# A change to a kernel

A Trainium2 kernel in Tile for eight cores. Each change is traced through the code before it is run; then its result is given, and at the end why.

## The inputs

From the reference program:

~~~python
D_MODEL = 2048
BATCH = 1
SEQ = 1024
DEPTH = 1
D_MIX = D_MODEL
D_CONV = D_MIX // 2
CONV_GROUPS = 8
CONV_WIDTH = 31
D_SSD = D_MIX - D_CONV
SSD_HEAD_DIM = 64
SSD_HEADS = D_SSD // SSD_HEAD_DIM
SSD_GROUPS = 2
SSD_STATE = 128
SSD_CONV_WIDTH = 4
SSD_CHUNK = 128
SSD_XBC = D_SSD + 2 * SSD_GROUPS * SSD_STATE
D_IN_TOTAL = 2 * D_CONV + D_SSD + SSD_XBC + SSD_HEADS
N_EXPERTS = 32
N_EXPERT_GROUPS = 8
EXPERTS_PER_GROUP = N_EXPERTS // N_EXPERT_GROUPS
TOP_K = 2
D_EXPERT = 512
MOE_BLOCK = 128
EPS = 1e-6
kernel_name = "hymba_conformer_ssd_grouped_moe_adaln"
_drawn_inputs = setup_float32
def setup_float32(seed: int = 0) -> dict:
    key = jax.random.key(0)
    ks = jax.random.split(key, 26)
    f32 = jnp.float32
    n = lambda k, s, sc: jax.random.normal(k, s, f32) * sc
    gn = SSD_GROUPS * SSD_STATE
    dt0 = jnp.exp(jax.random.uniform(ks[13], (DEPTH, SSD_HEADS), f32)
                  * (np.log(0.1) - np.log(1e-3)) + np.log(1e-3))
    return {
        "x": n(ks[0], (BATCH, SEQ, D_MODEL), 1.0),
        "c": n(ks[1], (BATCH, D_MODEL), 1.0),
        "w_mod": n(ks[2], (DEPTH, D_MODEL, 6 * D_MODEL), 0.5 * D_MODEL ** -0.5),
        "b_mod": n(ks[3], (DEPTH, 6 * D_MODEL), 0.02),
        "norm1_w": 1.0 + n(ks[4], (DEPTH, D_MODEL), 0.02),
        "w_in": n(ks[5], (DEPTH, D_MODEL, D_IN_TOTAL), D_MODEL ** -0.5),
        "conv_dw_w": n(ks[6], (DEPTH, CONV_WIDTH, D_CONV), CONV_WIDTH ** -0.5),
        "conv_dw_b": n(ks[7], (DEPTH, D_CONV), 0.02),
        "conv_ln_w": 1.0 + n(ks[8], (DEPTH, D_CONV), 0.02),
        "conv_ln_b": n(ks[9], (DEPTH, D_CONV), 0.02),
        "ssd_conv_w": n(ks[10], (DEPTH, SSD_CONV_WIDTH, SSD_XBC), SSD_CONV_WIDTH ** -0.5),
        "ssd_conv_b": n(ks[11], (DEPTH, SSD_XBC), 0.02),
        "a_log": jnp.log(jax.random.uniform(ks[12], (DEPTH, SSD_HEADS), f32, 1.0, 16.0)),
        "dt_bias": dt0 + jnp.log(-jnp.expm1(-dt0)),
        "d_skip": 1.0 + n(ks[14], (DEPTH, SSD_HEADS), 0.02),
        "ssd_norm_w": 1.0 + n(ks[15], (DEPTH, D_SSD), 0.02),
        "w_out": n(ks[16], (DEPTH, D_MIX, D_MODEL), D_MIX ** -0.5),
        "norm2_w": 1.0 + n(ks[17], (DEPTH, D_MODEL), 0.02),
        "w_router": n(ks[18], (D_MODEL, N_EXPERTS), D_MODEL ** -0.5),
        "router_bias": n(ks[19], (N_EXPERTS,), 0.01),
        "w_gate": n(ks[20], (DEPTH, N_EXPERTS, D_MODEL, D_EXPERT), D_MODEL ** -0.5),
        "w_up": n(ks[21], (DEPTH, N_EXPERTS, D_MODEL, D_EXPERT), D_MODEL ** -0.5),
        "w_down": n(ks[22], (DEPTH, N_EXPERTS, D_EXPERT, D_MODEL), D_EXPERT ** -0.5),
        "final_norm_w": 1.0 + n(ks[23], (D_MODEL,), 0.02),
    }
def setup_float32(seed=0):
    import zlib
    import numpy as np
    out = dict(_drawn_inputs(seed))
    spreads = {}
    factors = {'norm1_w': 3.723,
     'conv_dw_b': 13.842,
     'conv_ln_w': 21.635,
     'conv_ln_b': 23.286,
     'ssd_conv_b': 10.229,
     'd_skip': 51.264,
     'ssd_norm_w': 18.681,
     'final_norm_w': 8.13,
     'norm2_w': 4.422}
    for name, (base, spread) in spreads.items():
        noise = np.random.default_rng([zlib.crc32(name.encode()), seed]).standard_normal(out[name].shape)
        drawn = base * np.exp(spread * noise) if base else spread * noise
        out[name] = __import__('jax').numpy.asarray(drawn.astype(out[name].dtype))
    for name, factor in factors.items():
        out[name] = (out[name] * factor).astype(out[name].dtype)
    return out
def setup_inputs():
    return {k: jnp.asarray(v).astype(jnp.bfloat16) for k, v in setup_float32(0).items()}
~~~

## The kernel

This version passes the check below. Parts that the changes do not touch are left out, as marked.

~~~python
from contextlib import ExitStack
import concourse.bass as bass
from concourse import mybir
BF = mybir.dt.bfloat16
FP16 = mybir.dt.float16
F32 = mybir.dt.float32
I32 = mybir.dt.int32
U32 = mybir.dt.uint32
ALU = mybir.AluOpType
AF = mybir.ActivationFunctionType
AX = mybir.AxisListType
ENG = mybir.EngineType
GROUPS = [list(range(8))]
EPS = 1e-6
WS = 64.0
CAP = 512
SYNC = mybir.DependencyInfo(mybir.DependencyClass.Sync, mybir.DependencyReason.DATA)
NOSYNC = mybir.DependencyInfo(mybir.DependencyClass.NoSync, mybir.DependencyReason.DATA)
ALL8 = ("core_a", "core_b", "hbm")
def input_shard_spec():
    return {
        "conv_dw_w": (None, None, ALL8),
# ... lines 23 to 32 left out
def kernel(tc, ins, outs):
    nc = tc.nc
    mult, add, sub = ALU.mult, ALU.add, ALU.subtract
    es = ExitStack()
    cp = es.enter_context(tc.sbuf_pool(name="const", bufs=1))
    ident = cp.tile([128, 128], F32, name="ident")
# ... lines 39 to 41 left out
    identb = cp.tile([128, 128], BF, name="identb")
    nc.vector.tensor_copy(identb[:], ident[:])
    identh = cp.tile([128, 128], FP16, name="identh")
    nc.vector.tensor_copy(identh[:], ident[:])
    ones = cp.tile([128, 128], F32, name="ones")
    nc.vector.memset(ones[:], 1.0)
    onesb = cp.tile([128, 128], BF, name="onesb")
    nc.vector.memset(onesb[:], 1.0)
    upper = cp.tile([128, 128], F32, name="upper")
    nc.gpsimd.affine_select(out=upper[:], in_=ones[:], compare_op=ALU.is_ge, fill=0.0, base=0,
                            pattern=[[1, 128]], channel_multiplier=-1)
    maskadd = cp.tile([128, 128], F32, name="maskadd")
    nc.vector.tensor_scalar(maskadd[:], upper[:], 1.0, 1e30, sub, mult)
    upsb = cp.tile([128, 128], BF, name="upsb")
    nc.vector.tensor_tensor(upsb[:], upper[:], ident[:], sub)
    epst = cp.tile([128, 1], F32, name="epst")
    nc.vector.memset(epst[:], EPS)
    def rsqrt(out, in_, scale):
        nc.scalar.activation(out, in_, AF.Sqrt, bias=epst[:, 0:1], scale=scale)
        nc.vector.reciprocal(out, out)
    mp = es.enter_context(tc.sbuf_pool(name="mp", bufs=1))
    yb = mp.tile([128, 2, 8, 2, 128], BF, name="yb")
    ysq = mp.tile([128, 8, 128], F32, name="ysq")
    dg2 = mp.tile([128, 16, 128], FP16, name="dg2")
    rA = mp.tile([128, 8192], BF, name="rA")
    drp = es.enter_context(tc.tile_pool(name="drp", bufs=1, space=bass.MemoryType.DRAM))
# ... lines 68 to 71 left out
    prm = cp.tile([32, 128], BF, name="prm")
    prn = cp.tile([96, 128], BF, name="prn")
    bmr = cp.tile([96, 128], BF, name="bmr")
# ... lines 75 to 78 left out
    pT = cp.tile([128, 128], F32, name="pT")
    bmT = cp.tile([128, 96], F32, name="bmT")
    mod = cp.tile([128, 96], F32, name="mod")
    modmine = cp.tile([128, 12], F32, name="modmine")
    R = cp.tile([128, 1024], F32, name="R")
    modB = cp.tile([128, 8, 8], F32, name="modB")
    s1 = cp.tile([128, 16], F32, name="s1")
    shl = cp.tile([128, 16, 2], FP16, name="shl")
    chl = cp.tile([128, 16, 2], FP16, name="chl")
    hc = cp.tile([128, 4], BF, name="hc")
    dsk = cp.tile([128, 1], BF, name="dsk")
    dtbb = cp.tile([128, 1], BF, name="dtbb")
    dskf = cp.tile([128, 1], F32, name="dskf")
    wr = cp.tile([128, 16, 32], F32, name="wr")
    NDV, NPE = 27, 11
    dcv = cp.tile([128, NPE, 128], FP16, name="dcv")
    tap = cp.tile([128, 31], F32, name="tap")
    rbb = cp.tile([128, 32], BF, name="rbb")
    rbias = cp.tile([128, 32], F32, name="rbias")
    def small_params(q, pA):
# ... lines 99 to 116 left out
        wrb = pA.tile([128, 16, 32], BF, name="wrb")
# ... lines 118 to 121 left out
    def load(out, in_):
        i = nc.sync.dma_start(out=out, in_=in_)
        if len(chain) >= 3:
            tc.add_manual_dep(i.ins, chain[-3].name, SYNC, reason="bound on bulk loads in flight")
        chain.append(i.ins)
    def load_wo(t, pos, n, i):
        wv = ins["w_out"][0].rearrange("(k p) n -> p k n", p=128)
        v = t[:].rearrange("p (a k n) -> p a k n", a=2, k=8)[:, pos]
        for q in range(2):
            load(v[:, 4 * q:4 * q + 4, :], wv[:, 8 * i + 4 * q:8 * i + 4 * q + 4, n * 512:(n + 1) * 512])
        wos[n, i] = v
    def load_wgu(t, g):
        t = t[:].rearrange("p (i e k n) -> p i e k n", i=2, e=2, k=16)
        for i, nm in enumerate(("w_gate", "w_up")):
            for e in range(2):
                load(t[:, i, e, :, :], ins[nm][0, bass.ds(ex0 + (4 * g + e), 1)].rearrange("o (p k) n -> (o p) k n", p=128))
        return t
    def load_wd(t, g2_):
        t = t[:].rearrange("p (g i n) -> p g i n", g=2, i=2)
        for gg in range(2):
            for i in range(2):
                load(t[:, gg, i, :], ins["w_down"][0, bass.ds(ex0 + ((2 * g2_ + gg) * 4 + i), 1)].rearrange("o p n -> (o p) n"))
        return t
    def ring(pool):
        return pool.tile([128, 8192], BF, name="ring")
    es2 = ExitStack()
    lp = es2.enter_context(tc.sbuf_pool(name="long", bufs=1, side="right"))
    upad = lp.tile([128, 30 + 1024], F32, name="upad")
    zs = lp.tile([128, 1024], F32, name="zs")
    xsp = lp.tile([128, 3 + 1024], F32, name="xsp")
    bdp = lp.tile([66, 3 + 1024], F32, name="bdp")
    dta = lp.tile([128, 8, 2], F32, name="dta")
    for t, n in ((upad, 30), (xsp, 3), (bdp, 3)):
        nc.gpsimd.memset(t[:, 0:n], 0.0)
    dtr = lp.tile([128, 8, 2], F32, name="dtr")
    acc = [lp.tile([128, 1024 - 512 * i], F32, name=f"acc{i}") for i in range(2)]
    uh = lp.tile([128, 542], FP16, name="uh")
    ul = lp.tile([128, 542], FP16, name="ul")
    def short_conv(t, src, P, wcol, bcol, h):
        c = slice(512 * h, 512 * h + 512)
        nc.vector.tensor_scalar(t[:, c], src[:P, 512 * h:512 * h + 512], pT[:P, wcol:wcol + 1], pT[:P, bcol:bcol + 1],
                                mult, add)
        for j in range(1, 4):
            nc.vector.scalar_tensor_tensor(t[:, c], src[:P, 512 * h + j:512 * h + j + 512],
                                           pT[:P, wcol + j:wcol + j + 1], t[:, c], mult, add)
        nc.scalar.activation(t[:, c], t[:, c], AF.Silu)
    def conv_taps(hh):
        c = slice(hh * 512, hh * 512 + 512)
        for j in range(31):
# ... lines 171 to 181 left out
            else:
                up = lp.tile([128, 512], F32, name="up", bufs=2)
                nc.scalar.activation(up[:], u, AF.Copy, scale=tap[:, j:j + 1])
                nc.gpsimd.tensor_tensor(acc[1][:], up[:], acc[1][:], add)
    bcd = drp.tile([8 * 64, 1024], F32, name="bcd")
    esV = ExitStack()
    psV = esV.enter_context(tc.psum_pool(name="psV", bufs=1))
    bcs = lp.tile([64, 1024], F32, name="bcs")
    esP = ExitStack()
    pA = esP.enter_context(tc.sbuf_pool(name="pA", bufs=1))
    if True:
        xT = [rA[:].rearrange("p (k n) -> p k n", k=16), pA.tile([128, 16, 512], BF, name="xT1")[:]]
        NW = 592
        whi = pA.tile([128, 16, NW], FP16, name="whi")
        wlo = pA.tile([128, 16, NW], FP16, name="wlo")
        raws = []
        with tc.sbuf_pool(name="pA2", bufs=1, side="right") as pA2, tc.psum_pool(name="ps0", bufs=1) as ps0:
            tp = ps0.tile([128, 128], BF, name="tp", tag="m", bufs=1)
            nc.tensor.transpose(tp[:, :32], prm[:, :], identb[:32, :32])
            nc.vector.tensor_copy(pT[:, 0:32], tp[:, :32])
            cact = cp.tile([128, 16], F32, name="cact")
# ... lines 203 to 205 left out
            def matvec(pool, psm, ncol, colfn, base):
                nj = ncol // 128
                wm = ins["w_mod"][0].rearrange("(k p) n -> p k n", p=128)
                for i in range(4 * (ncol // 512)):
                    nk = 4 * 512 // ncol
                    st = pool.tile([128, nk, ncol], BF, name="stg", tag="stg", bufs=3)
# ... lines 212 to 218 left out
            ss = cp.tile([128, 8], F32, name="ss")
# ... lines 220 to 222 left out
            def x_load(t):
                xst[t] = pA2.tile([128, 2048], BF, name="stx", tag="stx", bufs=4)
                nc.sync.dma_start(out=xst[t][:], in_=xr[t])
            def x_transpose(t):
                for hf in range(2):
                    tpx = ps0.tile([128, 8, 128], BF, name="tpx", tag="tr", bufs=2)
                    for k in range(8):
                        kt = 8 * hf + k
                        nc.tensor.transpose(tpx[:, k, :], xst[t][:, kt * 128:(kt + 1) * 128], identb[:])
                    nc.vector.tensor_copy(xT[t // 4][:, 8 * hf:8 * hf + 8, (t % 4) * 128:(t % 4 + 1) * 128], tpx[:])
            def x_square(t):
                nc.scalar.activation(sqj, xst[t][:], AF.Square, accum_out=ss[:, t:t + 1])
            psm = ps0.tile([128, 8, 2], F32, name="psm", tag="m", bufs=1)
# ... lines 236 to 239 left out
            modA = cp.tile([128, 8, 4], F32, name="modA")
            with tc.collective(replica_groups=GROUPS, shared_outs=[modA[:]], sems=1) as cc:
                (recv,) = cc.sems
                inc = cc.remote_dma_broadcast_einops(modA[:], modmine[:, 0:4], remote_sem=recv,
                                                     repeat="R p f -> S p R f")
                cc.wait_inc(recv, inc, acquire=[modA[:]])
            tp2 = ps0.tile([128, 128], BF, name="tp2", tag="m", bufs=1)
            nc.tensor.transpose(tp2[:, :96], bmr[:, :], identb[:96, :96])
# ... lines 248 to 258 left out
            def load_raw(i):
                raw = pA2.tile([128, 4, 578], BF, name="raw", bufs=4)
                for k in range(4):
                    nc.sync.dma_start(
                        out=raw[:, k, 0:512].rearrange("p (j n) -> p j n", n=128),
                        in_=wi[:, 4 * i + k, 0:4096].rearrange("p (j n) -> p j n", j=4)[:, :, bass.ds(spid * 128, 128)])
                ksl = slice(4 * i, 4 * i + 4)
                nc.sync.dma_start(out=raw[:, :, 512:576], in_=wi[:, ksl, bass.ds(bc_off + 4096, 64)])
                nc.sync.dma_start(out=raw[:, :, 576:578], in_=wi[:, ksl, bass.ds(spid * 2 + 4608, 2)])
                raws.append(raw)
# ... lines 269 to 283 left out
            rstd = cp.tile([128, 8], F32, name="rstd")
            rsqrt(rstd[:], ss[:], 1.0 / 2048)
            for t in range(8):
                if t % 4 == 0:
                    psR = ps0.tile([128, 512], F32, name="psR", tag="tr", bufs=2)
                dg = pA2.tile([128, 128], F32, name="dg", bufs=2)
# ... lines 290 to 293 left out
            tp3 = ps0.tile([128, 128], BF, name="tp3", tag="m", bufs=1)
# ... lines 295 to 299 left out
            MC = [slice(0, 128), slice(128, 256), slice(256, 384), slice(384, 512), slice(512, 578)]
            sm = ps0.tile([128, 512], F32, name="sm", tag="m", bufs=1)
            sm2 = ps0.tile([128, 512], F32, name="sm2", tag="tr", bufs=2)
            psb = sm[:, 0:10].rearrange("p (m c) -> p m c", c=2)
            bias = cp.tile([128, 5], F32, name="bias")
            hbias = cp.tile([128, 1], F32, name="hbias")
            def mm_hi(ps, m, kt, h):
                nc.tensor.matmul(ps[:MC[m].stop - MC[m].start, :], whi[:, kt, MC[m]], xT[h][:, kt, :],
                                 start=(kt == 0), stop=False)
            def mm_lo(ps, m, kt, h):
                nc.tensor.matmul(ps[:MC[m].stop - MC[m].start, :], wlo[:, kt, MC[m]], xT[h][:, kt, :],
                                 start=False, stop=(kt == 15))
            def evac(h, ps, m):
                cs = slice(h * 512, (h + 1) * 512)
                P = 66 if m == 4 else 128
                tmp = pA.tile([128, 512], F32, name="tmp", bufs=2)
                nc.vector.tensor_tensor(tmp[:P], ps[:P], R[:P, cs], mult)
                b = bias[:P, m:m + 1]
                if m == 1:
                    sg = pA.tile([128, 512], F32, name="sg", bufs=2)
                    nc.scalar.activation(sg[:], tmp[:], AF.Tanh, bias=hbias[:, 0:1], scale=0.5)
                    evac.sg = sg
                elif m == 0:
                    a = pA.tile([128, 512], F32, name="af", bufs=1)
# ... lines 324 to 332 left out
            pst = {m: (psV.tile([128, 512], F32, name="pq", tag="A", bufs=2) if i < 2 else
                       ps0.tile([128, 512], F32, name="pp", bufs=3)) for i, m in enumerate(order)}
# ... lines 335 to 353 left out
            with tc.collective(replica_groups=GROUPS, shared_outs=[modB[:]], sems=1) as cc:
                (recv,) = cc.sems
                inc = cc.remote_dma_broadcast_einops(modB[:], modmine[:, 4:12], remote_sem=recv,
                                                     repeat="R p f -> S p R f")
                cc.wait_inc(recv, inc, acquire=[modB[:]])
            nc.vector.tensor_tensor(mod[:, 32:96], modB[:].rearrange("p a b -> p (a b)"), bmT[:, 32:96], add)
    def proj1(ms):
        for m in ms:
            ps = psV.tile([128, 512], F32, name="pq", tag="A", bufs=2)
            for kt in range(16):
                mm_hi(ps, m, kt, 1)
            for kk in range(16):
                mm_lo(ps, m, kk, 1)
            evac(1, ps, m)
# ... lines 368 to 371 left out
    with tc.collective(replica_groups=GROUPS, shared_outs=[bcd[:, :]], sems=1) as cc:
        (recv,) = cc.sems
        inc = cc.remote_dma_broadcast_einops(bcd[:, :].rearrange("(r p) f -> r p f", r=8), bcs[:],
                                             remote_sem=recv, repeat="R p f -> S R p f", strict_dest=False)
        cc.wait_inc(recv, inc, acquire=[bcd[:, :]])
    psdt = psV.tile([128, 8, 2], F32, name="psdt", tag="A", bufs=2)
    for t in range(8):
# ... lines 379 to 381 left out
    bvd = drp.tile([48, 128], F32, name="bvd")
    bv = mp.tile([128, 48], F32, name="bv")
# ... lines 384 to 386 left out
    tpv = psV.tile([128, 128], F32, name="tpv", tag="A", bufs=2)
    nc.tensor.transpose(tpv[:48, :], bv[:], ident[:])
    bvr = mp.tile([48, 128], F32, name="bvr")
    nc.vector.tensor_copy(bvr[:], tpv[:48, :])
    nc.sync.dma_start(out=bvd[:, :], in_=bvr[:])
    wrs = mp.tile([128, 16, 32], F32, name="wrs")
    nc.vector.tensor_tensor(wrs[:], wr[:], bv[:, 16:32].unsqueeze(2).to_broadcast([128, 16, 32]), mult)
    psh = psV.tile([128, 32], F32, name="psh", tag="A", bufs=2)
    for k in range(16):
        nc.tensor.matmul(psh[:], bv[:, 32 + k:33 + k].to_broadcast([128, 128]), wr[:, k, :], start=(k == 0), stop=(k == 15))
    lsh = mp.tile([128, 32], F32, name="lsh")
    nc.vector.tensor_copy(lsh[:], psh[:])
    sqr = mp.tile([128, 8, 1], F32, name="sqr")
    rg = mp.tile([128, 2], F32, name="rg")
    A2A = "R p h S f -> S p R h f"
    with tc.sbuf_pool(name="pB", bufs=1, side="right") as pB, tc.psum_pool(name="ps2", bufs=1) as ps2:
        BC = [pB.tile([128, 1024], F32, name=f"bc{i}") for i in range(2)]
        for i in range(2):
            nc.sync.dma_start(out=BC[i][:], in_=bcd[bass.ds(grp_off * 2 + 128 * i, 128), :])
        dt = pB.tile([128, 8, 2], F32, name="dt")
# ... lines 407 to 411 left out
        na = pB.tile([128, 2], F32, name="na")
        nc.scalar.activation(na[:], hc[:, 0:2], AF.Exp)
        da = pB.tile([128, 8, 2], F32, name="da")
        for h in range(2):
            nc.vector.tensor_scalar(da[:, :, h], dt[:, :, h], na[:, h:h + 1], -1.0, mult, mult)
        cs = pB.tile([128, 8, 2], F32, name="cs")
        pcs = ps2.tile([128, 16], F32, name="pcs", tag="B", bufs=3)
        nc.tensor.matmul(pcs[:], upper[:], da[:].rearrange("p a b -> p (a b)"), start=True, stop=True)
        nc.vector.tensor_copy(cs[:].rearrange("p a b -> p (a b)"), pcs[:])
        L = []
        E = []
        clast = pB.tile([128, 8, 2], F32, name="clast")
        for h in range(2):
            pb_ = ps2.tile([128, 8, 128], F32, name="csb", tag="B", bufs=3)
# ... lines 426 to 428 left out
            l_ = pB.tile([128, 8, 128], F32, name=f"L{h}")
# ... lines 430 to 432 left out
            e_ = pB.tile([128, 1024], F32, name=f"E{h}")
# ... lines 434 to 437 left out
        dts = pB.tile([128, 8, 2], F32, name="dts")
# ... lines 439 to 441 left out
        cdk = pB.tile([128, 8, 2], F32, name="cdk")
        nc.scalar.activation(cdk[:], clast[:], AF.Exp)
        xs = pB.tile([128, 1024], F32, name="xs")
        for h in range(2):
            short_conv(xs, xsp, 128, 32 + 58, 32 + 66, h)
        ptx = ps2.tile([128, 8, 128], F32, name="ptx", tag="B", bufs=3)
        for t in range(8):
            nc.tensor.transpose(ptx[:, t, :], xs[:, t * 128:(t + 1) * 128], ident[:])
        xd = pB.tile([128, 8, 2, 64], F32, name="xd")
        xdd = pB.tile([128, 8, 2, 64], F32, name="xdd")
# ... lines 452 to 454 left out
        ptb = ps2.tile([128, 8, 128], F32, name="ptb", tag="B", bufs=3)
        for t in range(8):
            nc.tensor.transpose(ptb[:, t, :], BC[0][:, t * 128:(t + 1) * 128], ident[:])
        btok = pB.tile([128, 8, 128], F32, name="btok")
        nc.scalar.copy(btok[:], ptb[:])
        pS = ps2.tile([128, 8, 128], F32, name="pS", tag="B", bufs=3)
# ... lines 461 to 463 left out
        H = pB.tile([128, 8, 128], F32, name="H")
# ... lines 465 to 469 left out
        pCB = ps2.tile([128, 8, 128], F32, name="pCB", tag="B", bufs=3)
# ... lines 471 to 473 left out
        py = ps2.tile([128, 8, 128], F32, name="py", tag="B", bufs=3)
# ... lines 475 to 489 left out
        ysd = pB.tile([128, 2, 8, 128], BF, name="ysd")
        yv = [ysd[:, i].rearrange("p a b -> p (a b)") for i in range(2)]
        sqx = pB.tile([128, 1024], F32, name="sqx")
        nc.scalar.activation(sqx[:], xs[:], AF.Square)
        psq = ps2.tile([128, 8, 1], F32, name="psq", tag="B", bufs=3)
# ... lines 495 to 498 left out
        sqs = pB.tile([128, 8, 1], F32, name="sqs")
        nc.vector.tensor_copy(sqs[:], psq[:])
        nc.vector.scalar_tensor_tensor(yv[1].bitcast(FP16), xs[:], pT[:, 48:49], yv[0], mult, sub)
        with tc.collective(replica_groups=GROUPS, shared_outs=[yb[:, 0], sqr[:]], sems=2) as cc:
            r0, r1 = cc.sems
            inc0 = cc.remote_dma_broadcast_einops(yb[:, 0], ysd[:], remote_sem=r0, rearrange=A2A)
            inc1 = cc.remote_dma_broadcast_einops(sqr[:], sqs[:], remote_sem=r1, rearrange="R P S F -> S P R F")
            cc.wait_inc(r0, inc0, acquire=[yb[:, 0]])
            cc.wait_inc(r1, inc1, acquire=[sqr[:]])
    nc.vector.tensor_reduce(rg[:], sqr[:].rearrange("p (g r) o -> p g (r o)", g=2), AX.X, add)
    rsqrt(rg[:], rg[:], 1.0 / 512)
    esW = ExitStack()
    ringB = esW.enter_context(tc.sbuf_pool(name="ringB", bufs=3))
# ... lines 512 to 518 left out
    onesm = pV.tile([128, 128], F32, name="onesm")
    nc.vector.memset(onesm[:], 1.0 / 128)
    ycd = pV.tile([128, 2, 8, 128], BF, name="ycd")
# ... lines 522 to 524 left out
    pcv = psV.tile([128, 512], F32, name="pcv", tag="A", bufs=2)
    conv_taps(1)
    H2 = range(2)
    uc = [pV.tile([128, 512], F32, name=f"uc{h}") for h in H2]
    sq = [pV.tile([128, 512], F32, name=f"sq{h}") for h in H2]
    for h in H2:
        nc.vector.tensor_tensor(uc[h][:], acc[0][:, h * 512:h * 512 + 512], pcv[:] if h else acc[1][:], add)
        pm = psV.tile([128, 512], F32, name="pm", tag="A", bufs=2)
# ... lines 533 to 535 left out
        pvv = psV.tile([128, 512], F32, name="pvv", tag="A", bufs=2)
# ... lines 537 to 546 left out
    with tc.collective(replica_groups=GROUPS, shared_outs=[yb[:, 1]], sems=1) as cc:
        (recv,) = cc.sems
        inc = cc.remote_dma_broadcast_einops(yb[:, 1], ycd[:], remote_sem=recv, rearrange=A2A)
        cc.wait_inc(recv, inc, acquire=[yb[:, 1]])
    h2all = drp.tile([1024, 2048], BF, name="h2all")
    x1all = drp.tile([1024, 2048], BF, name="x1all")
    gidall = mp.tile([128, 8, 5], F32, name="gidall")
    gid = mp.tile([128, 5], F32, name="gid")
    x1r = ysq[:].rearrange("p a b -> p (a b)").bitcast(BF)
    iot8 = mp.tile([128, 8], F32, name="iot8")
    tri = mp.tile([128, 4, 4], F32, name="tri")
    i128 = mp.tile([128, 128], FP16, name="i128")
    tok = mp.tile([128, 8], F32, name="tok")
# ... lines 560 to 566 left out
    selc = mp.tile([32, 2, 8], FP16, name="selc")
# ... lines 568 to 570 left out
    tg = mp.tile([128, 8, 5], F32, name="tg")
    nc.vector.tensor_copy(tg[:, :, 0], tok[:])
    with tc.sbuf_pool(name="pC", bufs=1, side="right", reuse_waits="tile") as pC, tc.psum_pool(name="ps3", bufs=1) as ps3:
        bvb = [pC.tile([128, 2048], F32, name=f"bvb{i}") for i in range(3)]
# ... lines 575 to 577 left out
        xo = pC.tile([128, 2048], BF, name="xo")
        load(xo[:], ins["x"][0, bass.ds(spid * 128, 128), :])
        x1 = pC.tile([128, 2048], F32, name="x1")
        junk = pC.tile([128, 512], F32, name="junk")
        s2 = pC.tile([128, 4], F32, name="s2")
        st2 = pC.tile([128, 1], F32, name="st2")
        def wo_mm(n, ks, i):
            ps = ps3.tile([128, 512], F32, name="mx", bufs=4)
            for j, k in enumerate(ks):
                yk = yb[:, i, k % 8]
                nc.tensor.matmul(ps[:], yk[:, 0, :], wos[n, k // 8][:, k % 8, :], start=(j == 0), stop=False)
                wo_mm.last = nc.tensor.matmul(ps[:], yk[:, 1, :].bitcast(FP16), wos[n, k // 8][:, k % 8, :], start=False, stop=(k == ks[-1]))
            return ps
        for n in range(4):
# ... lines 592 to 595 left out
            if n == 0:
                tc.add_manual_dep(stat.ins, wo_mm.last.ins.name, NOSYNC, reason="order on the tensor engine")
            nc.vector.scalar_tensor_tensor(x1[:, c], p1[:], rg[:, 1:2], x1[:, c], mult, add)
        plg = ps3.tile([128, 32], F32, name="plg", bufs=1)
        for n in range(4):
# ... lines 601 to 606 left out
            tph = ps3.tile([128, 4, 128], F32, name="tph", tag="m", bufs=1)
            for k in range(4):
                nc.tensor.transpose(tph[:, k, :], x1[:, (4 * n + k) * 128:(4 * n + k + 1) * 128], ident[:])
            x1T = pC.tile([128, 4, 128], F32, name="x1T", bufs=2)
# ... lines 611 to 616 left out
        sc = pC.tile([128, 8, 4], F32, name="sc")
        scf = sc[:].rearrange("p a b -> p (a b)")
        nc.vector.scalar_tensor_tensor(scf, plg[:], st2[:, 0:1], lsh[:], mult, add)
        rows = pC.tile([128, 2048], BF, name="rows")
        def h2_rows(i):
            for n in (2 * i, 2 * i + 1):
                c = slice(512 * n, 512 * n + 512)
                h2 = pC.tile([128, 512], F32, name="h2", bufs=2)
                q = nc.vector.scalar_tensor_tensor(h2[:], x1[:, c], st2[:, 0:1], bvb[1][:, c], mult, mult)
                if i == 1:
                    tc.add_manual_dep(q.ins, routed.ins.name, NOSYNC, reason="routing first")
                nc.vector.tensor_tensor(rows[:, c], h2[:], bvb[2][:, c], add)
        h2_rows(0)
        sel = pC.tile([128, 8, 4], F32, name="sel")
        self_ = sel[:].rearrange("p a b -> p (a b)")
        nc.scalar.activation(scf, scf, AF.Exp, scale=-1.0)
# ... lines 633 to 635 left out
        hi2 = pC.tile([128, 8, 2], F32, name="hi2")
        lo2 = pC.tile([128, 8, 2], F32, name="lo2")
        nc.vector.tensor_tensor(hi2[:], sel[:, :, 0:2], sel[:, :, 2:4], ALU.max)
        nc.vector.tensor_tensor(lo2[:], sel[:, :, 0:2], sel[:, :, 2:4], ALU.min)
        m1 = pC.tile([128, 8], F32, name="m1")
        m2 = pC.tile([128, 8], F32, name="m2")
        t2 = pC.tile([128, 8], F32, name="t2")
# ... lines 643 to 647 left out
        gmx = pC.tile([128, 1], F32, name="gmx")
        nc.vector.tensor_reduce(gmx[:], m1[:], AX.X, ALU.max)
        ne = pC.tile([128, 8], F32, name="ne")
# ... lines 651 to 653 left out
        goh = pC.tile([128, 8], F32, name="goh")
        nc.vector.tensor_scalar(goh[:], iot8[:], gid[:, 0:1], None, ALU.is_equal)
        vals = pC.tile([128, 2, 4], F32, name="vals")
        tmpg = pC.tile([128, 8, 4], F32, name="tmpg")
# ... lines 658 to 660 left out
        gt = pC.tile([128, 4, 4], F32, name="gt")
        eq = pC.tile([128, 4, 4], F32, name="eq")
# ... lines 663 to 668 left out
        rk = pC.tile([128, 4], F32, name="rk")
        nc.vector.tensor_reduce(rk[:], gt[:], AX.X, add)
        gw = pC.tile([128, 4], F32, name="gw")
        nc.vector.scalar_tensor_tensor(gw[:], rk[:], 1.5, vals[:, 1, :], ALU.is_lt, mult)
        gs = pC.tile([128, 1], F32, name="gs")
# ... lines 674 to 681 left out
        with tc.collective(replica_groups=GROUPS, shared_outs=[gidall[:], h2all[:, :]], sems=3) as cc:
            r0, r1, r2 = cc.sems
            def send_rows(i, r):
                return cc.remote_dma_broadcast_einops(hv[:, :, 1024 * i:1024 * i + 1024], rows[:, 1024 * i:1024 * i + 1024],
                                                      remote_sem=r, repeat="R p f -> S R p f", strict_dest=False)
            inc1 = send_rows(0, r1)
            inc = cc.remote_dma_broadcast_einops(gidall[:], gid[:], remote_sem=r0, repeat="R p f -> S p R f")
            inc2 = send_rows(1, r2)
            cc.wait_inc(r0, inc, acquire=[gidall[:]])
            cc.wait_inc(r1, inc1, acquire=[h2all[:, 0:1024]])
            cc.wait_inc(r2, inc2, acquire=[h2all[:, 1024:2048]])
    esC.close()
    esV.close()
    es2.close()
    lst = mp.tile([128, 8], U32, name="lst")
    own = mp.tile([128, 1], U32, name="own")
    seg = mp.tile([128, 20], I32, name="seg")
    ringC = esW.enter_context(tc.sbuf_pool(name="ringC", bufs=1, reuse_waits="tile"))
    ringD = esW.enter_context(tc.sbuf_pool(name="ringD", bufs=1, reuse_waits="tile"))
    wgt = [rA if p is None else ring(p) for p in (ringC, None, ringB, ringB, ringB, ringD, ringC, ringB)]
    wgu = [load_wgu(t, g) for g, t in enumerate(wgt)]
    dmp = es.enter_context(tc.sbuf_pool(name="moe_h", bufs=1, side="right"))
    hbg = dmp.tile([128, 8, 2, CAP], BF, name="hbg")
    stgs = [dmp.tile([128, 8, CAP], BF, name=f"stage{i}") for i in range(2)]
# ... lines 706 to 708 left out
    HsT = pD.tile([128, 17 * 1024], BF, name="HsT")
    HsV = HsT[:, 0:16 * 1024].rearrange("p (k n) -> p k n", k=16)
# ... lines 711 to 713 left out
    sgm = [pD.tile([128, CAP], F32, name=f"sgm{i}") for i in range(2)]
    psu = [psU.tile([128, CAP], F32, name=f"up{i}") for i in range(4)]
# ... lines 716 to 718 left out
    with tc.psum_pool(name="ps4", bufs=1) as ps4:
        oh = pI.tile([128, 8, 8], BF, name="oh")
        i8 = iot8[:].unsqueeze(1).to_broadcast([128, 8, 8])
        nc.vector.tensor_tensor(oh[:], i8, gidall[:, :, 0:1].to_broadcast([128, 8, 8]), ALU.is_equal)
        olt = pI.tile([128, 8, 8], BF, name="olt")
        nc.vector.tensor_tensor(olt[:], gidall[:, :, 0:1].to_broadcast([128, 8, 8]), i8, ALU.is_lt)
        px = ps4.tile([128, 8, 8], F32, name="px", tag="m", bufs=1)
        nc.tensor.matmul(px[:], upsb[:], oh[:], start=True, stop=False, skip_group_check=True)
        pn = ps4.tile([128, 2, 8], F32, name="pn", tag="w", bufs=1)
# ... lines 728 to 733 left out
        d3 = pI.tile([128, 8, 8], F32, name="d3")
        nc.vector.tensor_tensor(d3[:], px[:], oh[:], mult)
        dst = pI.tile([128, 8], F32, name="dst")
# ... lines 737 to 741 left out
        NO = pI.tile([128, 2, 8], F32, name="NO")
        di = pI.tile([128, 8], I32, name="di")
        dhl = pI.tile([128, 2, 8], I32, name="dhl")
# ... lines 745 to 747 left out
        fhl = pI.tile([128, 2, 8], FP16, name="fhl")
        nc.vector.tensor_copy(fhl[:], dhl[:])
        At = pI.tile([128, 8, 128], FP16, name="At")
        nc.vector.tensor_tensor(At[:], i128[:].unsqueeze(1).to_broadcast([128, 8, 128]),
                                fhl[:, 1, :].unsqueeze(2).to_broadcast([128, 8, 128]), ALU.is_equal)
        ohh = pI.tile([128, 8, 8], FP16, name="ohh")
        nc.vector.tensor_tensor(ohh[:], i8, fhl[:, 0, :].unsqueeze(2).to_broadcast([128, 8, 8]), ALU.is_equal)
        nc.vector.tensor_copy(tg[:, :, 1:5], gidall[:, :, 1:5])
        Bt = pI.tile([128, 8, 5, 8], FP16, name="Bt")
        nc.vector.tensor_tensor(Bt[:], ohh[:].unsqueeze(2).to_broadcast([128, 8, 5, 8]),
                                tg[:].unsqueeze(3).to_broadcast([128, 8, 5, 8]), mult)
        pl = ps4.tile([128, 5, 8], F32, name="pl", tag="m", bufs=1)
# ... lines 760 to 763 left out
        gwS = pI.tile([128, 8, 4], FP16, name="gwS")
        nc.vector.tensor_copy(gwS[:].rearrange("p h e -> p e h"), pl[:, 1:5, :])
        nc.vector.tensor_copy(NO[:], pn[:])
        N, O = NO[:, 0, :], NO[:, 1, :]
# ... lines 768 to 770 left out
        for c in range(8):
            gr = hbg[:, 2 * (c % 4):2 * (c % 4) + 2].rearrange("p a b c -> p (a b c)")
            gather = nc.gpsimd.indirect_dma_start(out=gr, out_offset=None, in_=h2all[:, :],
                                                  in_offset=bass.IndirectOffsetOnAxis(ap=lst[:, c:c + 1], axis=0))
            gv = gr.rearrange("p (a k) -> p k a", k=16)
            for hf in range(2):
                tpr = ps4.tile([128, 8, 128], BF, name="tpg", tag="t", bufs=2)
                for k in range(8):
                    nc.tensor.transpose(tpr[:, k, :], gv[:, 8 * hf + k, :], identb[:])
                eng = nc.vector.tensor_copy if hf else nc.scalar.copy
                eng(HsV[:, 8 * hf:8 * hf + 8, c * 128:(c + 1) * 128], tpr[:])
        tpw = ps4.tile([32, 128], FP16, name="tpw", tag="m", bufs=1)
        nc.tensor.transpose(tpw[:], gwS[:].rearrange("p h e -> p (h e)"), identh[:])
        gwT = pI.tile([32, 128], FP16, name="gwT")
        nc.vector.tensor_copy(gwT[:], tpw[:])
        for i in range(2):
            for hh in range(2):
                pw = ps4.tile([128, 4, 128], F32, name="pw", tag="w", bufs=1)
# ... lines 789 to 792 left out
        ovf = pI.tile([128, 8], F32, name="ovf")
        ov4 = pI.tile([128, 4], F32, name="ov4")
        ovt = pI.tile([128, 8], F32, name="ovt")
# ... lines 796 to 804 left out
    def val(col, engines, lo, hi_):
        return nc.values_load(seg[0:1, col:col + 1], engines=engines, min_val=lo, max_val=hi_,
                              skip_runtime_bounds_check_because=why)
    def set_shape(col, idx):
        regs = []
        for e, en in ((nc.tensor, ENG.PE), (nc.scalar, ENG.Activation), (nc.vector, ENG.DVE)):
            n = val(col, (en,), 1, CAP)
            rs = [e.shape_register(idx), e.shape_register(idx + 8)]
            e.move_shape([rs[0]], [[(1, n)]])
            if en != ENG.PE:
                e.move_shape([rs[1]], [[(1, n), (CAP, 2)]])
            regs.append(rs)
        return regs
# ... lines 818 to 821 left out
    psg = {}
    def stage(off, hf):
        win = HsT[:, bass.ds(off + 8192 * hf, 8192)].rearrange("p (k n) -> p k n", k=8)
        return nc.vector.tensor_copy(stgs[hf][:], win[:, :, 0:CAP])
    def gate_up(g, hf):
        rp = regs[g][0][0]
        if hf == 0:
            psg[g] = [psG.tile([128, CAP], F32, name="gt", bufs=4) for _ in range(2)]
        for i in range(2):
            for pr in range(2):
                ps = psg[g][pr] if i == 0 else psu[2 * (g % 2) + pr]
                for k in range(8):
                    nc.tensor.matmul(ps[:].shape_from_register(rp), wgu[g][:, i, pr, 8 * hf + k, :],
                                     stgs[hf][:, k, :].shape_from_register(rp),
                                     start=(hf == 0 and k == 0), stop=(hf == 1 and k == 7))
    def hidden_a(g):
        ra = regs[g][1][0]
        for pr in range(2):
            nc.scalar.activation(sgm[pr][:].shape_from_register(ra), psg[g][pr][:].shape_from_register(ra), AF.Silu)
            p = nc.gpsimd.tensor_tensor(hbg[:, g, pr, :], sgm[pr][:], gwb[:, pr, bass.ds(poffs[g], CAP)], mult)
        for m in (2 * g, 2 * g + 1):
            d = nc.gpsimd.tensor_scalar(dg2[:, m, :], ident[:], mod[:, 80 + m:81 + m], None, mult)
            tc.add_manual_dep(d.ins, p.ins.name, NOSYNC, reason="not before the hidden activations")
    def hidden_b(g):
        return [nc.vector.tensor_tensor(hbg[:, g, pr, :], hbg[:, g, pr, :], psu[2 * (g % 2) + pr][:], mult) for pr in range(2)]
    if True:
        with tc.collective(replica_groups=GROUPS, shared_outs=[x1all[:, :]], sems=1) as cc:
# ... lines 849 to 853 left out
            for g in range(8):
                gate_up(g, 0)
                s0 = stage(offs[g + 1], 0) if g < 7 else None
                hb = hidden_b(g - 1) if g else []
                if s0 is not None:
                    for h_ in hb:
                        tc.add_manual_dep(h_.ins, s0.ins.name, NOSYNC, reason="the next stage first")
                gate_up(g, 1)
                if g < 7:
                    s1_ = stage(offs[g + 1], 1)
                    for h_ in hb:
                        tc.add_manual_dep(s1_.ins, h_.ins.name, NOSYNC, reason="in this order")
                hidden_a(g)
            hidden_b(7)
            cc.wait_inc(recv, inc, acquire=[x1all[:, :]])
        wds = [load_wd(rA if p is None else ring(p), g) for g, p in enumerate((None, ringB, ringB, ringD))]
        yo = wgt[6][:].rearrange("p (m n) -> p m n", m=16)
        ooff = val(19, (ENG.DVE,), 0, 1024)
        flag = nc.values_load(seg[0:1, 16:17], min_val=0, max_val=1, skip_runtime_bounds_check_because=why)
        with tc.If(flag > 0):
            og = val(17, (ENG.SP,), 0, 7)
            wt = wgt[7][:].rearrange("p (i e k n) -> p i e k n", i=2, e=2, k=16)
            for i, nm in enumerate(("w_gate", "w_up")):
                for e in range(2):
                    nc.sync.dma_start(out=wt[:, i, e, :, :],
                                      in_=ins[nm][0, bass.ds(ex0 + (4 * og + e), 1)].rearrange("o (p k) n -> (o p) k n", p=128))
            for hf in range(2):
                win = HsT[:, bass.ds(ooff + 8192 * hf, 8192)].rearrange("p (k n) -> p k n", k=8)
                nc.vector.tensor_copy(stgs[hf][:], win[:, :, 0:CAP])
# ... lines 883 to 895 left out
            for m in range(16):
                for i in range(2):
                    nc.tensor.matmul(psu[m % 4][:], wdo[:, i, m * 128:(m + 1) * 128], hbo[:, i, :], start=(i == 0), stop=(i == 1))
                nc.vector.tensor_copy(yo[:, m, :], psu[m % 4][:])
    esA.close()
    pF = es.enter_context(tc.sbuf_pool(name="pF", bufs=1, side="right"))
    yR = [pF.tile([128, 8, 4, 128], BF, name="yR", bufs=2) for _ in range(4)]
    xg = R[:].bitcast(BF)
    nc.gpsimd.indirect_dma_start(out=xg, out_offset=None, in_=x1all[:, :],
                                 in_offset=bass.IndirectOffsetOnAxis(ap=own[:, 0:1], axis=0))
    fwb = x1r
    nc.sync.dma_start(out=fwb, in_=ins["final_norm_w"][:].unsqueeze(0).to_broadcast([128, 2048]))
    sf = pF.tile([128, 4], F32, name="sf")
    tf = yb[:].rearrange("p a b c d -> p (a b c d)").bitcast(F32)
    junk = wrs[:].rearrange("p a b -> p (a b)")
    yss = [stgs[i // 2][:, 4 * (i % 2):4 * (i % 2) + 4, :] for i in range(4)]
    with tc.sbuf_pool(name="pEB", bufs=1, side="right") as pEB, tc.psum_pool(name="psE2", bufs=1) as psE2:
        def down(b):
            yT = pEB.tile([128, 4, 1024 + CAP], BF, name="yT", bufs=2)
            nc.vector.tensor_copy(yT[:, :, bass.ds(ooff, CAP)], yo[:, 4 * b:4 * b + 4, :])
            for g in range(8):
                rp, ra2 = regs[g][0][0], regs[g][1][1]
                ys = yss[g % 4]
                wd = wds[g // 2][:, g % 2]
                for j in range(2):
                    ps = psE2.tile([128, 2, CAP], F32, name="dn", bufs=3)
                    for jj in range(2):
                        m = 4 * b + 2 * j + jj
                        for i in range(2):
                            nc.tensor.matmul(ps[:, jj, :].shape_from_register(rp), wd[:, i, m * 128:(m + 1) * 128],
                                             hbg[:, g, i, :].shape_from_register(rp), start=(i == 0), stop=(i == 1))
                    nc.scalar.activation(ys[:, 2 * j:2 * j + 2, :].shape_from_register(ra2),
                                         ps[:].shape_from_register(ra2), AF.Copy)
                nc.vector.tensor_copy(yT[:, :, bass.ds(offs[g], CAP)], ys)
            return yT
        def total(b):
            pf = psE2.tile([128, 4, 128], F32, name="pf", bufs=2)
            for k in range(4):
                for r in range(8):
                    nc.tensor.matmul(pf[:, k, :], yR[b][:, r, k, :], dg2[:, 4 * b + k, :], start=(r == 0), stop=(r == 7),
                                     skip_group_check=True)
            c = slice(512 * b, 512 * b + 512)
            nc.vector.tensor_tensor(tf[:, c], pf[:].rearrange("p a b -> p (a b)"), xg[:, c], add)
            nc.scalar.activation(junk, tf[:, c], AF.Square, accum_out=sf[:, b:b + 1])
        for b in range(4):
            yT = down(b)
            with tc.collective(replica_groups=GROUPS, shared_outs=[yR[b][:]], sems=1) as cc:
                (recv,) = cc.sems
                inc = cc.remote_dma_broadcast_einops(yR[b][:], yT[:, :, 0:1024], remote_sem=recv,
                                                     rearrange="R p m (S l) -> S p R m l")
                cc.wait_inc(recv, inc, acquire=[yR[b][:]])
            if b:
                total(b - 1)
        total(3)
    esW.close()
    with tc.sbuf_pool(name="pG", bufs=1, side="right") as pG:
        st = pG.tile([128, 1], F32, name="st")
        nc.vector.tensor_reduce(st[:], sf[:], AX.X, add)
        rsqrt(st[:], st[:], 1.0 / 2048)
        orow = pG.tile([128, 2048], BF, name="orow")
        nc.vector.scalar_tensor_tensor(orow[:], tf, st[:, 0:1], fwb, mult, mult)
        oall = pG.tile([128, 8, 2048], BF, name="oall")
        with tc.collective(replica_groups=GROUPS, shared_outs=[oall[:]], sems=1) as cc:
            (recv,) = cc.sems
            inc = cc.remote_dma_broadcast_einops(oall[:], orow[:], remote_sem=recv, repeat="R p f -> S p R f")
            cc.wait_inc(recv, inc, acquire=[oall[:]])
        prev = []
        for c in range(8):
            i = nc.gpsimd.indirect_dma_start(out=outs[0][0], out_offset=bass.IndirectOffsetOnAxis(ap=lst[:, c:c + 1], axis=0),
                                             in_=oall[:, c, :], in_offset=None)
            for p in prev:
                tc.declare_no_dep(i.ins, p.ins.name, reason="disjoint rows of the output")
            prev.append(i)
    es.close()
~~~

## The check

Each version is built for the chip and then run in the instruction-level simulator with its race detector on. The run must end, and the outputs must be finite and agree with the reference within bounds. A version can fail by a data race, a semaphore race, a deadlock, NaN or inf, wrong values, a read of memory that it has not written, or a refusal by the build. The simulator fills memory that was never written with NaN and refuses most reads of bytes that still belong to an earlier tile. Tile gives a tile its slot at its first write; tiles of one tag take their slots in the order in which the code first writes them, while other ready work may be reordered; a deadlock over slots is found when the kernel is built.

## Change 1, to the kernel above

~~~diff
--- before.py
+++ after.py
@@ -778,7 +778,9 @@
                 for k in range(8):
                     nc.tensor.transpose(tpr[:, k, :], gv[:, 8 * hf + k, :], identb[:])
                 eng = nc.vector.tensor_copy if hf else nc.scalar.copy
-                eng(HsV[:, 8 * hf:8 * hf + 8, c * 128:(c + 1) * 128], tpr[:])
+                last = eng(HsV[:, 8 * hf:8 * hf + 8, c * 128:(c + 1) * 128], tpr[:])
+        i = nc.vector.tensor_copy(x1r[:, 0:1], x1r[:, 0:1])
+        tc.add_manual_dep(i.ins, last.ins.name, NOSYNC, reason="the gathers go first")
         tpw = ps4.tile([32, 128], FP16, name="tpw", tag="m", bufs=1)
         nc.tensor.transpose(tpw[:], gwS[:].rearrange("p h e -> p (h e)"), identh[:])
         gwT = pI.tile([32, 128], FP16, name="gwT")
@@ -866,7 +868,8 @@
                 hidden_a(g)
             hidden_b(7)
             cc.wait_inc(recv, inc, acquire=[x1all[:, :]])
-        wds = [load_wd(rA if p is None else ring(p), g) for g, p in enumerate((None, ringB, ringB, ringD))]
+        wdt = [rA if p is None else ring(p) for p in (None, ringB, ringB, ringD)]
+        wds = [load_wd(t, g) for g, t in enumerate(wdt)]
         yo = wgt[6][:].rearrange("p (m n) -> p m n", m=16)
         ooff = val(19, (ENG.DVE,), 0, 1024)
         flag = nc.values_load(seg[0:1, 16:17], min_val=0, max_val=1, skip_runtime_bounds_check_because=why)
@@ -906,7 +909,7 @@
     fwb = x1r
     nc.sync.dma_start(out=fwb, in_=ins["final_norm_w"][:].unsqueeze(0).to_broadcast([128, 2048]))
     sf = pF.tile([128, 4], F32, name="sf")
-    tf = yb[:].rearrange("p a b c d -> p (a b c d)").bitcast(F32)
+    ybf = yb[:].rearrange("p a b c d -> p (a b c d)")
     junk = wrs[:].rearrange("p a b -> p (a b)")
     yss = [stgs[i // 2][:, 4 * (i % 2):4 * (i % 2) + 4, :] for i in range(4)]
     with tc.sbuf_pool(name="pEB", bufs=1, side="right") as pEB, tc.psum_pool(name="psE2", bufs=1) as psE2:
@@ -934,36 +937,56 @@
                 for r in range(8):
                     nc.tensor.matmul(pf[:, k, :], yR[b][:, r, k, :], dg2[:, 4 * b + k, :], start=(r == 0), stop=(r == 7),
                                      skip_group_check=True)
-            c = slice(512 * b, 512 * b + 512)
-            nc.vector.tensor_tensor(tf[:, c], pf[:].rearrange("p a b -> p (a b)"), xg[:, c], add)
-            nc.scalar.activation(junk, tf[:, c], AF.Square, accum_out=sf[:, b:b + 1])
+            t = ybf[:, 1024 * (b % 2):1024 * (b % 2) + 1024].bitcast(F32)
+            nc.vector.tensor_tensor(t, pf[:].rearrange("p a b -> p (a b)"), xg[:, 512 * b:512 * b + 512], add)
+            nc.vector.tensor_tensor(pay[b], t, fwb[:, 512 * b:512 * b + 512], mult)
+            nc.scalar.activation(junk, t, AF.Square, accum_out=sf[:, b:b + 1])
+        def send_total(cc, b, sem):
+            src, dstv = (pay[b], oq[b]) if b < 3 else (pay3, oq3)
+            return cc.remote_dma_broadcast_einops(dstv, src, remote_sem=sem, repeat="R p f -> S p R f")
+        pay3 = ybf[:, 2048:2562]
+        pay = [At[:].rearrange("p a b -> p (a b)").bitcast(BF)[:, 0:512], At[:].rearrange("p a b -> p (a b)").bitcast(BF)[:, 512:1024],
+               ybf[:, 3072:3584], pay3[:, 0:512]]
+        o01 = wgt[7][:].rearrange("p (b r n) -> p b r n", b=2, r=8)
+        oq2 = rA[:, 0:4096].rearrange("p (r n) -> p r n", r=8)
+        oq3 = wdt[3][:, 0:8 * 514].rearrange("p (r n) -> p r n", r=8)
+        oq = [o01[:, 0], o01[:, 1], oq2]
         for b in range(4):
             yT = down(b)
-            with tc.collective(replica_groups=GROUPS, shared_outs=[yR[b][:]], sems=1) as cc:
-                (recv,) = cc.sems
-                inc = cc.remote_dma_broadcast_einops(yR[b][:], yT[:, :, 0:1024], remote_sem=recv,
+            souts = [yR[b][:]] + ([oq[b - 2]] if b > 1 else []) + ([oq[2]] if b == 3 else [])
+            with tc.collective(replica_groups=GROUPS, shared_outs=souts, sems=len(souts)) as cc:
+                inc = cc.remote_dma_broadcast_einops(yR[b][:], yT[:, :, 0:1024], remote_sem=cc.sems[0],
                                                      rearrange="R p m (S l) -> S p R m l")
-                cc.wait_inc(recv, inc, acquire=[yR[b][:]])
-            if b:
+                if b > 1:
+                    incs = [send_total(cc, b - 2, cc.sems[1])]
+                if b == 3:
+                    total(2)
+                    incs.append(send_total(cc, 2, cc.sems[2]))
+                cc.wait_inc(cc.sems[0], inc, acquire=[yR[b][:]])
+                if b > 1:
+                    for k, n in enumerate(incs):
+                        cc.wait_inc(cc.sems[1 + k], n, acquire=[souts[1 + k]])
+            if 0 < b < 3:
                 total(b - 1)
         total(3)
-    esW.close()
-    with tc.sbuf_pool(name="pG", bufs=1, side="right") as pG:
-        st = pG.tile([128, 1], F32, name="st")
-        nc.vector.tensor_reduce(st[:], sf[:], AX.X, add)
-        rsqrt(st[:], st[:], 1.0 / 2048)
-        orow = pG.tile([128, 2048], BF, name="orow")
-        nc.vector.scalar_tensor_tensor(orow[:], tf, st[:, 0:1], fwb, mult, mult)
-        oall = pG.tile([128, 8, 2048], BF, name="oall")
-        with tc.collective(replica_groups=GROUPS, shared_outs=[oall[:]], sems=1) as cc:
+        nc.vector.tensor_reduce(pay3[:, 512:514].bitcast(F32), sf[:], AX.X, add)
+        with tc.collective(replica_groups=GROUPS, shared_outs=[oq3], sems=1) as cc:
             (recv,) = cc.sems
-            inc = cc.remote_dma_broadcast_einops(oall[:], orow[:], remote_sem=recv, repeat="R p f -> S p R f")
-            cc.wait_inc(recv, inc, acquire=[oall[:]])
+            inc = send_total(cc, 3, recv)
+            cc.wait_inc(recv, inc, acquire=[oq3])
+        rst = pF.tile([128, 8], F32, name="rst")
+        nc.vector.tensor_copy(rst[:], oq3[:, :, 512:514].bitcast(F32).rearrange("p r n -> p (r n)"))
+        rsqrt(rst[:], rst[:], 1.0 / 2048)
         prev = []
         for c in range(8):
+            orow = wdt[1 + c // 4][:, 2048 * (c % 4):2048 * (c % 4) + 2048]
+            nc.vector.tensor_scalar(orow[:, 0:1024].rearrange("p (b n) -> p b n", b=2), o01[:, :, c, :], rst[:, c:c + 1], None, mult)
+            nc.vector.tensor_scalar(orow[:, 1024:1536], oq2[:, c, :], rst[:, c:c + 1], None, mult)
+            nc.scalar.activation(orow[:, 1536:2048], oq3[:, c, 0:512], AF.Copy, scale=rst[:, c:c + 1])
             i = nc.gpsimd.indirect_dma_start(out=outs[0][0], out_offset=bass.IndirectOffsetOnAxis(ap=lst[:, c:c + 1], axis=0),
-                                             in_=oall[:, c, :], in_offset=None)
+                                             in_=orow, in_offset=None)
             for p in prev:
                 tc.declare_no_dep(i.ins, p.ins.name, reason="disjoint rows of the output")
             prev.append(i)
+    esW.close()
     es.close()
~~~

### Trace

1. The diff in order.
   - Gather loop: keeps `last`, then adds a vector copy of `x1r[:, 0:1]` onto itself, ordered after `last`.
   - `wds`: the four tiles are made first as `wdt` (`rA`, two from ringB, one from ringD), then loaded.
   - `tf` goes; `ybf` is the flat view of `yb`, 4096 bf16.
   - `total`: writes `t` (half of `ybf[0:2048]`), `pay[b]`, `sf`; the views `At`, `wgt[7]`, `rA` and `wdt[3]` become payloads and destinations.
   - Loop over b: collectives with 1, 1, 2, 3 semaphores; `total(2)` moves inside the collective of b=3.
   - Tail: pG goes; `pay3` carries a sum of squares; `rst` is new in pF; rows are built in `wdt[1]` and `wdt[2]`; `esW.close()` moves to the end.

2. The added copy. `last` at c=7, hf=1 is `nc.vector.tensor_copy`, since `eng` takes vector when `hf` is nonzero. The no-sync edge therefore joins two vector instructions, and the argument order matches the earlier edge where a bulk load follows `chain[-3]`. The copy's bytes are the same in and out, so no partial overlap exists. Who wrote `x1r` first? That lies in the left-out lines near 674-681 or 849-853, and the send in 849-853 is left out too. Nothing printed contradicts a write before this point, but this stays unproven.

3. Slots of the rings. From `wgt`, ringB's tiles are indices 2, 3, 4, then 7; with `bufs=3`, `wgt[7]` takes the slot of `wgt[2]`. `wdt[1]` takes that of `wgt[3]`, `wdt[2]` that of `wgt[4]`. Does keeping `wgt[7]` alive to the end starve one of them? No further ringB tile is made, so three live tiles sit in three slots. ringD has `wgt[5]` then `wdt[3]`, one slot, `wgt[5]` last read in `gate_up(5, 1)`. First writes keep the old order, because `load_wd` runs over g=0..3 as before. No slot cycle arises here.

4. Layout of `ybf`. `t` uses 0:1024 for even b and 1024:2048 for odd b, each 512 F32. `pay3` is 2048:2562, `pay[2]` is 3072:3584; all are disjoint and below 4096. `At` is 8*128 FP16 = 1024 elements, so `pay[0]` and `pay[1]` fill 0:512 and 512:1024. The last reads of `yb` as matmul input are in `wo_mm`, long before.

5. Is `At` still allocated? It comes from `pI`, whose opening is left out, and `esA.close()` stands before pF. On the left side a pool opened after ringD would have to close before `esW`; on the right one inside `es`, next to `dmp`, would live on. The printed lines do not say which. If it were inside `esA`, `total(0)` would use `At` after its pool had closed. This is the main doubt left open.

6. Destinations. `o01` is 2*8*512 = 8192 elements, `oq2` 4096, `oq3` 8*514 = 4112 of 8192. Could a peer write `oq2` while this core's `down(3)` still reads `rA` as `wds[0]`? `oq[2]` enters `souts` only at b=3, after `yT = down(b)` in the code, so it is a declared output following those reads. `oq[0]` and `oq[1]` lie in `wgt[7]`, last read by `gate_up(7, 1)` or overwritten in the `If`, both earlier. `oq3` sits over `wds[3]`, read for g=6,7 in `down(3)`, and is declared only in the last collective. These are closed by the `shared_outs` lists.

7. Loop trips. b=0: one semaphore, no total. b=1: `total(0)` after its acquire. b=2: `souts = [yR[2], oq[0]]`, sends `pay[0]` on `sems[1]`, waits both, then `total(1)`. b=3: `souts = [yR[3], oq[1], oq[2]]`; sends `pay[1]` on `sems[1]`, runs `total(2)`, sends `pay[2]` on `sems[2]`. The waits take `incs[0]` with `sems[1]` and `souts[1]`, `incs[1]` with `sems[2]` and `souts[2]`; every semaphore has a single kind of increment. `total(3)` and the final send complete the four.

8. Can `total(2)` inside a collective lock up? It needs `yR[2]`, acquired at b=2, and a `pf` bank. `yR` has two buffers: `yR[2]` waits for `total(0)`, `yR[3]` for `total(1)`, both earlier in code. No wait leads back to b=3's own receipt. Compute inside a collective also appears in the x1all block.

9. Each `t` is reused two trips later; `total(2)` rewrites what `total(0)`'s vector multiply and scalar Square read, and tile accesses are tracked. `fwb` is loaded before `total(0)`, as the sync load onto `x1r` precedes it in code. PSUM input count is one per vector instruction: `pf` with `xg`.

10. The statistic. `pay3[:, 512:514]` begins at element 2560, byte 5120, a multiple of 4, within the alignment that the Trainium skill's SBUF page asks. The destination rows are 1028 bytes, also divisible by 4, so the F32 view has steps 257 and count 8. Merging `(r n)` with n=1 over step 257 leaves one strided dim; whether the builder's rearrange takes it is unseen, though the pattern is expressible. The reduction writes F32.

11. Arithmetic. Row c gets `x_total * fw`, rounded to bf16, times 1/sqrt(mean + eps) of core c: the old `orow` value with one extra rounding. `rst[:, c]` and slot c of each destination both come from rank c, and `lst[:, c]` indexes the same rank's rows. Columns run 0:1024 from `o01`, 1024:1536 from `oq2`, 1536:2048 from `oq3`. The scalar Copy with a per-partition scale has the form already in `conv_taps`.

12. Output rows. c=0..3 use `wdt[1]` at 0, 2048, 4096, 6144; c=4..7 the same in `wdt[2]`. Each slice is written once, after `down(3)` has read those weights; the scatter reads it after its three writers. The undeclared order is only among disjoint rows. `esW.close()` now follows these uses. Space falls by pG's 36 KiB and grows by 32 bytes.

13. Weighing. No fault was followed to a failure. The riskiest new access visible is the remote write of `oq2` over `rA`, closed by `([oq[2]] if b == 3 else [])` after `down(3)`. Above it in doubt stands the lifetime of `At`; then the strided merge. The forecast is a pass.

Verdict before the run: it passes the check (chance of passing: 75 in 100).

### Result

The version produced NaN or inf.

~~~text
concourse.bass_interp.WorkerFailure: Worker process crashed during simulation: 1 (exit code 1), 2 (exit code 1), 6 (exit code 1), 7 (exit code 1), 8 (exit code 1)
Worker 1 raised bass_rust.NonfiniteError: yb_121 has 1 nan elements, 0.0015199416342412452%
(The other workers' errors are in this exception's `raised`, and on stderr.)
~~~

## Trying a fix

Worker 1's message counts 1 NaN in `yb_121`, 0.0015199416342412452% of what it read. That is 1 in 65792, and 65792 = 128 * 514: the whole of `pay3`, `ybf[:, 2048:2562]`, read as bf16 by the last `send_total`. Its first 512 columns are rounded products; columns 512:514 hold one F32 sum, written through `pay3[:, 512:514].bitcast(F32)`. Its lower 16 bits are arbitrary and, as a bf16, are NaN or inf when bits 7 to 14 are all ones. `(pay3, oq3)` sends those halves as numbers and sets the fault off. The copy has to name a dtype in which every element is finite. F32 does: the sum is whole, and two finite bf16 side by side form a finite F32. The other bf16 payloads hold no F32 halves.

~~~diff
--- before.py
+++ after.py
@@ -943,7 +943,8 @@
             nc.scalar.activation(junk, t, AF.Square, accum_out=sf[:, b:b + 1])
         def send_total(cc, b, sem):
-            src, dstv = (pay[b], oq[b]) if b < 3 else (pay3, oq3)
+            src, dstv = (pay[b], oq[b]) if b < 3 else (pay3f, oq3f)
             return cc.remote_dma_broadcast_einops(dstv, src, remote_sem=sem, repeat="R p f -> S p R f")
         pay3 = ybf[:, 2048:2562]
+        pay3f = ybf[:, 2048:2562].bitcast(F32)
         pay = [At[:].rearrange("p a b -> p (a b)").bitcast(BF)[:, 0:512], At[:].rearrange("p a b -> p (a b)").bitcast(BF)[:, 512:1024],
                ybf[:, 3072:3584], pay3[:, 0:512]]
@@ -951,4 +952,5 @@
         oq2 = rA[:, 0:4096].rearrange("p (r n) -> p r n", r=8)
         oq3 = wdt[3][:, 0:8 * 514].rearrange("p (r n) -> p r n", r=8)
+        oq3f = wdt[3][:, 0:8 * 514].bitcast(F32).rearrange("p (r n) -> p r n", r=8)
         oq = [o01[:, 0], o01[:, 1], oq2]
         for b in range(4):
@@ -971,8 +973,8 @@
         total(3)
         nc.vector.tensor_reduce(pay3[:, 512:514].bitcast(F32), sf[:], AX.X, add)
-        with tc.collective(replica_groups=GROUPS, shared_outs=[oq3], sems=1) as cc:
+        with tc.collective(replica_groups=GROUPS, shared_outs=[oq3f], sems=1) as cc:
             (recv,) = cc.sems
             inc = send_total(cc, 3, recv)
-            cc.wait_inc(recv, inc, acquire=[oq3])
+            cc.wait_inc(recv, inc, acquire=[oq3f])
         rst = pF.tile([128, 8], F32, name="rst")
         nc.vector.tensor_copy(rst[:], oq3[:, :, 512:514].bitcast(F32).rearrange("p r n -> p (r n)"))
~~~

The last send now reads 257 F32 elements per partition, all finite, and delivers the same 1028 bytes to rows of `oq3`. The bf16 and F32 readers afterwards see unchanged bytes at unchanged offsets. No space, semaphore or count changes. The new risk is a bitcast view as a collective's destination, which no printed line has. A fault in the tail, such as a race around the reused rings, could still have been hidden by the crash, but none was found. Chance of passing: 87 in 100.

The patched version passed the check.

The run confirms that sending the same bytes through F32 views ends the finding; a chip was not tried. The patch quiets the check: the broadcast delivers the bits it did before, so no arithmetic is cured. It adds no order and gives up nothing of the change. No other printed place needs the mend.

## Why change 1 failed

The rule follows from the message and the patched run: the source of a broadcast with `repeat=` may hold no NaN or inf in the dtype its view names. Before the change `orow` travelled as rounded bf16 products and the sums stayed in the F32 tiles `sf` and `st`.

On a chip the broadcast would move the bytes and the receiver's `bitcast(F32)` would rejoin them, the Trainium skill's DMA page giving memcpy as the default operation, so only the checker objects (not run).

The trace in hindsight. Step 10 went wrong. It took "`pay3[:, 512:514]` begins at element 2560, byte 5120", checked alignment and strides, noted "The reduction writes F32", and assumed that the payload could travel in a bf16 view. It never asked what number each half would be in that view, although the check lists NaN or inf as a failure. Step 13 carried the omission on: its list of doubts names the `oq2` write, `At` and the strided merge, but not the F32 bits in the payload, and it forecast a pass.

The kernel already sends FP16 bits in BF tiles (`yv[1].bitcast(FP16)`). What protects that line is the format: a finite FP16 pattern stays at or below 0x7BFF apart from the sign, below the bf16 inf and NaN patterns. An F32 low half has no such bound.

The doubt about `At` in step 5 was no fault: the patched version uses the same views and passes. The strided merge in step 10 was accepted by the build, since the failing version reached simulation, and the patched version keeps it.

To carry over. When a change packs F32 bits into a bf16 buffer that is sent or read under the bf16 type, check whether each 16-bit half can be a NaN or inf pattern in that type; alignment alone does not settle it.
